# A change to a kernel

A Trainium2 kernel in Tile for eight cores. Each change is traced through the code before it is run; then its result is given, and at the end why.

## The inputs

From the reference program:

~~~python
D_MODEL = 2048
BATCH = 1
SEQ = 512
DEPTH = 1
HEAD_DIM = 128
ATTN_HEADS = 8
ATTN_KV_HEADS = 2
ATTN_WIDTH = ATTN_HEADS * HEAD_DIM
KV_WIDTH = ATTN_KV_HEADS * HEAD_DIM
DN_HEADS = 8
DN_KEY_DIM = 128
DN_VAL_DIM = 128
DN_KEY_WIDTH = DN_HEADS * DN_KEY_DIM
DN_VAL_WIDTH = DN_HEADS * DN_VAL_DIM
MIX_WIDTH = ATTN_WIDTH + DN_VAL_WIDTH
N_DIR = 2
DN_QKV_WIDTH = 2 * DN_KEY_WIDTH + DN_VAL_WIDTH
IN_WIDTH = ATTN_WIDTH + 2 * KV_WIDTH + DN_QKV_WIDTH + DN_VAL_WIDTH + 2 * N_DIR * DN_HEADS
SHORT_CONV = 3
FFN_CONV = 3
D_FF = 5632
GRID_W = 64
ROPE_THETA = 10000.0
Q_BLOCK = 128
DN_CHUNK = 64
NORM_EPS = 1e-6
N_MOD = 6
kernel_name = "hymba_axial_gqa_gated_deltanet_convffn_adaln"
_drawn_inputs = setup_float32
def setup_float32(seed: int = 0) -> dict:
    key = jax.random.key(0)
    ks = jax.random.split(key, 17)
    f32 = jnp.float32
    nrm = lambda k_, shape, s: jax.random.normal(k_, shape, f32) * s
    x = jax.random.normal(ks[0], (BATCH, SEQ, D_MODEL), f32)
    c = jax.random.normal(ks[1], (BATCH, D_MODEL), f32)
    w_ada = nrm(ks[2], (DEPTH, D_MODEL, N_MOD * D_MODEL), D_MODEL ** -0.5)
    b_ada = nrm(ks[3], (DEPTH, N_MOD * D_MODEL), 0.02)
    w_in = nrm(ks[4], (DEPTH, D_MODEL, IN_WIDTH), D_MODEL ** -0.5)
    attn_q_norm = 1.0 + nrm(ks[5], (DEPTH, HEAD_DIM), 0.02)
    attn_k_norm = 1.0 + nrm(ks[6], (DEPTH, HEAD_DIM), 0.02)
    dn_conv_w = nrm(ks[7], (DEPTH, SHORT_CONV, DN_QKV_WIDTH), SHORT_CONV ** -0.5)
    dn_A_log = jnp.log(jax.random.uniform(ks[8], (DEPTH, N_DIR, DN_HEADS), f32, 1.0, 16.0))
    dt = jnp.exp(jax.random.uniform(ks[9], (DEPTH, N_DIR, DN_HEADS), f32,
                                    float(np.log(1e-3)), float(np.log(1e-1))))
    dn_dt_bias = dt + jnp.log(-jnp.expm1(-dt))
    dn_norm_w = 1.0 + nrm(ks[10], (DEPTH, DN_VAL_DIM), 0.02)
    w_out = nrm(ks[11], (DEPTH, MIX_WIDTH, D_MODEL), MIX_WIDTH ** -0.5)
    w_up = nrm(ks[12], (DEPTH, D_MODEL, 2 * D_FF), D_MODEL ** -0.5)
    w_ffn_conv = nrm(ks[13], (DEPTH, FFN_CONV, 2 * D_FF), FFN_CONV ** -0.5)
    b_ffn_conv = nrm(ks[14], (DEPTH, 2 * D_FF), 0.02)
    w_down = nrm(ks[15], (DEPTH, D_FF, D_MODEL), D_FF ** -0.5)
    final_norm = 1.0 + nrm(ks[16], (D_MODEL,), 0.02)
    return {"x": x, "c": c, "w_ada": w_ada, "b_ada": b_ada, "w_in": w_in,
            "attn_q_norm": attn_q_norm, "attn_k_norm": attn_k_norm, "dn_conv_w": dn_conv_w,
            "dn_A_log": dn_A_log, "dn_dt_bias": dn_dt_bias, "dn_norm_w": dn_norm_w,
            "w_out": w_out, "w_up": w_up, "w_ffn_conv": w_ffn_conv, "b_ffn_conv": b_ffn_conv,
            "w_down": w_down, "final_norm": final_norm}
def setup_float32(seed=0):
    import zlib
    import numpy as np
    out = dict(_drawn_inputs(seed))
    spreads = {}
    factors = {'attn_q_norm': 8.0,
     'attn_k_norm': 8.0,
     'dn_norm_w': 7.012,
     'b_ffn_conv': 4.912,
     'final_norm': 2.906}
    for name, (base, spread) in spreads.items():
        noise = np.random.default_rng([zlib.crc32(name.encode()), seed]).standard_normal(out[name].shape)
        drawn = base * np.exp(spread * noise) if base else spread * noise
        out[name] = __import__('jax').numpy.asarray(drawn.astype(out[name].dtype))
    for name, factor in factors.items():
        out[name] = (out[name] * factor).astype(out[name].dtype)
    return out
def setup_inputs():
    return {k: jnp.asarray(v).astype(jnp.bfloat16) for k, v in setup_float32(0).items()}
~~~

## The kernel

This version passes the check below. Parts that the changes do not touch are left out, as marked.

~~~python
import math
import ml_dtypes
import numpy as np
import concourse.bass as bass
from concourse import mybir
AF = mybir.ActivationFunctionType
ALU = mybir.AluOpType
BF = mybir.dt.bfloat16
F32 = mybir.dt.float32
MUL, ADD, SUB, MAX, MIN = ALU.mult, ALU.add, ALU.subtract, ALU.max, ALU.min
P = 128
S = 512
D = 2048
KT = 16
EPS = 1e-6
HD = 128
FW = 704
AW = 1024
KVW = 256
HOFF = KT * 2 * 704 * 2
KB = 1024
UPSEG = ((0, 704, 0), (640, 704, 704), (0, 640, 768))
def upcol(i):
    return i * P if i < 5 else (768 + (i - 5) * P if i < 10 else 640)
def input_shard_spec():
    return {"w_down": (None, ("core_a", "core_b", "hbm"), None)}
def _consts():
    i = np.arange(P)
    k, j = i[:, None], i[None, :]
    blk = 16
    kb, jb = k // blk, j // blk
    c = {}
    c["ident"] = (k == j)
    c["ones"] = np.ones((P, P))
    c["cmF"] = (k > j)
    c["cmB"] = (k < j)
    c["triF"] = (k <= j)
    c["triB"] = (k >= j)
    c["negF"] = np.where(k > j, -30000.0, 0.0)
    c["negB"] = np.where(k < j, -30000.0, 0.0)
    c["bdF"] = (kb == jb) & (k < j)
    c["bdB"] = (kb == jb) & (k > j)
    c["obF"] = kb < jb
    c["obB"] = kb > jb
    rot = np.zeros((P, P))
    for base in (0, 64):
        for a in range(32):
            rot[base + 32 + a, base + a] = -1.0
            rot[base + a, base + 32 + a] = 1.0
    c["rot"] = rot
    c["bsum"] = (k % 16) == (j % 16)
    names = list(c)
    arr = np.concatenate([np.asarray(c[n], np.float32) for n in names], axis=1)
    pos = np.arange(S)
    inv = 10000.0 ** (-np.arange(0, 64, 2, dtype=np.float32) / 64.0)
    ar = (pos // 64).astype(np.float32)[:, None] * inv
    ac = (pos % 64).astype(np.float32)[:, None] * inv
    cosT = np.concatenate([np.cos(ar), np.cos(ar), np.cos(ac), np.cos(ac)], 1).T
    sinT = np.concatenate([np.sin(ar), np.sin(ar), np.sin(ac), np.sin(ac)], 1).T
    sel = np.zeros((P, 2, 32), np.float32)
    for s_ in range(8):
        for q in range(16):
            for e in range(2):
                sel[s_ * 16 + q, e, e * 16 + q] = 1.0
    arr = np.concatenate([arr, cosT, sinT, sel.reshape(P, 64)], axis=1)
    return names, arr.astype(ml_dtypes.bfloat16)
M2K = {"P1": "w1", "Q1": "w2", "OT": "w4", "G1": "w5", "N": "w0", "NT": "w1", "H1": "w2", "NT2": "w3", "N2": "w5",
       "HH": "x0", "zv": "x1", "nw": "x2", "qdec": "x3", "Aq": "x4", "kdec": "x5",
# ... lines 69 to 72 left out
WOFF = {"dk": 84, "dq": 88, "dv": 92, "av": 96, "ak": 100, "aq": 104, "dz": 108, "gt": 112}
SILU, LNEXP = "silu_and_others", "natural_log_exp_and_others"
def kernel(tc, ins, outs):
    nc = tc.nc
    ctx_pools = []
    def pool(name, bufs=1, psum=False):
        g = tc.psum_pool(name=name, bufs=bufs) if psum else tc.sbuf_pool(name=name, bufs=bufs)
        p = g.__enter__()
        ctx_pools.append(g)
        return p
    pid = nc.sync.partition_id()
    vpid = nc.vector.partition_id()
    cst = pool("cst")
    M = pool("M")
# ... lines 87 to 89 left out
    psH = pool("psH", 2, True)
    dn = pool("dn")
    PS = {"mm": psA, "t": psB, "h": psH}
    def mt_(name, shape, off, dt=BF):
        return M.tile(shape, dt, name=name, offset=int(off * KB))
    def mm(out, lhsT, rhs, start=True, stop=True):
        return nc.tensor.matmul(out, lhsT, rhs, start=start, stop=stop)
    NOSYNC = mybir.DependencyInfo(mybir.DependencyClass.NoSync, mybir.DependencyReason.DATA)
    table = {"cur": None, "pre": None, "since": []}
    def use_table(need):
        if table["cur"] == need:
            return
        p = nc.scalar.preload_act_table_set(need)
        for i in table["since"]:
            tc.add_manual_dep(p.ins, i.ins.name, NOSYNC, reason="act table order")
        if table["pre"] is not None:
            tc.add_manual_dep(p.ins, table["pre"].ins.name, NOSYNC, reason="act table order")
        table.update(cur=need, pre=p, since=[])
    def act(out, in_, f, **kw):
        need = {AF.Silu: SILU, AF.Exp: LNEXP, AF.Ln: LNEXP}.get(f)
        if need:
            use_table(need)
        i = nc.scalar.activation(out, in_, f, **kw)
        if need:
            tc.add_manual_dep(i.ins, table["pre"].ins.name, NOSYNC, reason="act table order")
            table["since"].append(i)
        return i
    lastld = [None]
    def load(out, in_):
        i = nc.sync.dma_start(out=out, in_=in_)
        if lastld[0] is not None:
            tc.add_manual_dep(i.ins, lastld[0].ins.name, NOSYNC, reason="load order")
        lastld[0] = i
        return i
    def bankf(tag="mm"):
        return PS[tag].tile([P, S], F32, name=tag, tag=tag)
    def bankh(tag="t"):
        return PS[tag].tile([P, 1024], BF, name=tag, tag=tag)
    V = nc.vector
    G = nc.gpsimd
    flip = [0]
    def evac(out, in_):
        flip[0] ^= 1
        if flip[0]:
            V.tensor_copy(out, in_)
        else:
            act(out, in_, AF.Copy)
    use_table(SILU)
    names, arr = _consts()
    NCONST = arr.shape[1]
    cdram = nc.inline_tensor(arr, name="kconsts")
    ctile = cst.tile([P, NCONST], BF, name="ctile")
    C = {n: ctile[:, i * P:(i + 1) * P] for i, n in enumerate(names)}
    o0 = len(names) * P
    cosT = ctile[:, o0:o0 + S]
    sinT = ctile[:, o0 + S:o0 + 2 * S]
    sel = ctile[:, o0 + 2 * S:o0 + 2 * S + 64].rearrange("p (j m) -> p j m", j=2)
    ident = C["ident"]
    bs16 = C["bsum"][:, 0:16]
    GRP = [list(range(8))]
    modr = cst.tile([32, P], F32, name="modr")
    modg = cst.tile([16, P], F32, name="modg")
    mod2r = cst.tile([48, P], F32, name="mod2r")
    x_in = ins["x"]
    crow = cst.tile([KT, P], BF, name="crow")
    load(crow[:], ins["c"][0].rearrange("(k p) -> k p", p=P))
    nc.scalar.dma_start(out=ctile[:], in_=cdram[:, :])
    apid = nc.scalar.partition_id()
    badaR = cst.tile([6, 256], BF, name="badaR")
    nc.scalar.dma_start(out=badaR[:], in_=ins["b_ada"][0].rearrange("(j r c) -> j r c", j=6, r=8)[:, bass.ds(apid, 1), :].squeeze(1))
    xt = mt_("xt", [P, 4, D], 121)
    for t in range(4):
        load(xt[:, t, :], x_in[0, t * P:(t + 1) * P, :])
    wada_v = ins["w_ada"][0].rearrange("(k p) (j r c) -> p k j r c", p=P, j=6, r=8)
    ada_t = {}
    def load_ada(j, off):
        ada_t[j] = mt_(f"ada{j}", [P, KT, 256], off)
        load(ada_t[j][:], wada_v[:, :, j, bass.ds(pid, 1), :].squeeze(2))
    load_ada(1, 137)
    load_ada(0, 145)
# ... lines 170 to 174 left out
    def load_w(name, base, idx, n=P, after=None):
        t = mt_("w_" + name, [P, KT, n], WOFF[name])
        if after is not None:
            V.tensor_copy(t[0:1, 0, 0:1], after)
        load(t[:], win[:, :, bass.ds(idx * n + base, n)] if idx is not None else win[:, :, base:base + n])
        wq[name] = t
    load_w("gt", G0, None, 32)
    load_w("dk", QKV0 + 1024, pid)
    rowsT = cst.tile([P, P], BF, name="rowsT")
    V.memset(rowsT[:], 0.0)
    load(rowsT[0:9, :], ins["dn_conv_w"][0].rearrange("t (a h c) -> (t a) h c", a=3, h=8)[:, bass.ds(pid, 1), :].squeeze(1))
    load(rowsT[9:10, :], ins["attn_q_norm"][0:1, :])
    load(rowsT[10:11, :], ins["attn_k_norm"][0:1, :])
    dtb = cst.tile([P, 16], BF, name="dtb")
    load(dtb[:], ins["dn_dt_bias"].rearrange("a b c -> a (b c)").to_broadcast([P, 16]))
    alog = cst.tile([P, 16], BF, name="alog")
    load(alog[:], ins["dn_A_log"].rearrange("a b c -> a (b c)").to_broadcast([P, 16]))
    identf = cst.tile([P, P], F32, name="identf")
    V.tensor_copy(identf[:], ident)
    cc_g = tc.collective(replica_groups=GRP, shared_outs=[modr[:], modg[:]], sems=2)
    cc = cc_g.__enter__()
    def allgather(cc, dst, src, pat, sem, acq):
        inc = cc.remote_dma_broadcast_einops(dst, src, remote_sem=sem, repeat=pat)
        cc.wait_inc(sem, inc, acquire=[acq])
    def alltoall(cc, dst, src, pat, sem, acq):
        inc = cc.remote_dma_broadcast_einops(dst, src, remote_sem=sem, rearrange=pat)
        cc.wait_inc(sem, inc, acquire=[acq])
    pt = bankh()
    nc.tensor.transpose(pt[:, 0:KT], crow[:], ident[0:KT, 0:KT])
    cT = cst.tile([P, KT], BF, name="cT")
    act(cT[:], pt[:, 0:KT], AF.Silu)
    use_table(LNEXP)
    pt = bankh()
    nc.tensor.transpose(pt[:, 0:6], badaR[:, 0:128], ident[0:6, 0:6])
    nc.tensor.transpose(pt[:, 6:12], badaR[:, 128:256], ident[0:6, 0:6])
    badaT = cst.tile([P, 12], F32, name="badaT")
    V.tensor_copy(badaT[:], pt[:, 0:12])
    bview = badaT[:].rearrange("p (t j) -> p j t", t=2)
    def mod_send(js, nm, recv, sem, tag):
        n = len(js) * 2
        m = cst.tile([P, n], F32, name=nm)
        ps = PS[tag].tile([P, n], F32, name=tag, tag=tag)
        for a, j in enumerate(js):
            for t in range(2):
                for k in range(KT):
                    mm(ps[:, a * 2 + t:a * 2 + t + 1], ada_t[j][:, k, t * P:(t + 1) * P], cT[:, k:k + 1], k == 0, k == KT - 1)
        for a, j in enumerate(js):
            V.tensor_tensor(m[:, a * 2:a * 2 + 2], ps[:, a * 2:a * 2 + 2], bview[:, j, :], ADD)
        ps = PS[tag].tile([n, P], F32, name=tag, tag=tag)
        nc.tensor.transpose(ps[:], m[:], identf[:])
        mt = cst.tile([n, P], F32, name=nm + "t")
        V.tensor_copy(mt[:], ps[:])
        allgather(cc, recv[:], mt[:], "R f p -> S (R f) p", sem, recv[:])
        return mt
    def mod_recv(n, recv, tag):
        ps = PS[tag].tile([P, 8, n], F32, name=tag, tag=tag)
        nc.tensor.transpose(ps[:].rearrange("p r f -> p (r f)"), recv[:], identf[0:8 * n, 0:8 * n])
        return ps
    ss = cst.tile([P, 4], F32, name="ss")
    rx = cst.tile([P, 4], F32, name="rx")
    hn1 = mt_("hn1", [P, KT, S], 0)
    for t in range(4):
        junk = mt_("junk", [P, D], 24)
        if t % 2 == 0:
            act(junk[:], xt[:, t, :], AF.Square, accum_out=ss[:, t:t + 1])
        else:
            junk2 = mt_("junk2", [P, D], 28)
            V.scalar_tensor_tensor(junk2[:], xt[:, t, :], 1.0, xt[:, t, :], MUL, MUL, accum_out=ss[:, t:t + 1])
        act(rx[:, t:t + 1], ss[:, t:t + 1], AF.Ln, scale=1.0 / D, bias=epsc(nc, cst, EPS))
        act(rx[:, t:t + 1], rx[:, t:t + 1], AF.Exp, scale=-0.5)
        V.tensor_scalar(xt[:, t, :], xt[:, t, :], rx[:, t:t + 1], None, MUL)
        for k2 in range(2):
            pt = bankh("mm")
            for u in range(8):
                k = k2 * 8 + u
                nc.tensor.transpose(pt[:, u * P:(u + 1) * P], xt[:, t, k * P:(k + 1) * P], ident)
            evac(hn1[:, k2 * 8:k2 * 8 + 8, t * P:(t + 1) * P], pt[:].rearrange("p (u c) -> p u c", u=8))
    mod1t = mod_send([1, 0], "mod1", modr, cc.sems[0], "t")
    hold = mod1t[0:1, 0:1]
    load_w("dq", QKV0, pid, after=hold)
    load_w("dv", QKV0 + 2048, pid)
    kvh = pid // 4
    load_w("ak", AW, kvh)
    load_w("aq", 0, pid)
    load_w("av", AW + KVW, kvh)
    load_ada(2, 60)
    wout = mt_("wout", [P, 2, D], 113)
    load(wout[:], ins["w_out"][0].rearrange("(u r p) c -> p u r c", u=2, r=8)[:, :, bass.ds(pid, 1), :].squeeze(2))
    load_w("dz", Z0, pid)
    nwb = cst.tile([P, P], BF, name="nwb")
    load(nwb[:], ins["dn_norm_w"][0:1, :].to_broadcast([P, P]))
    xown = mt_("xown", [64, D], 153)
    xv = x_in[0].rearrange("(t r q) c -> t r q c", t=4, r=8)
    for t in range(4):
        load(xown[t * 16:(t + 1) * 16, :], xv[t, bass.ds(pid, 1), :, :].squeeze(0))
    load_ada(4, 36)
    load_ada(3, 44)
    load_ada(5, 52)
    modp = mod_recv(4, modr, "t")
    sc1 = cst.tile([P, KT], F32, name="sc1")
    sh1 = cst.tile([P, KT], F32, name="sh1")
    V.tensor_scalar(sc1[:].rearrange("p (r t) -> p r t", t=2), modp[:, :, 0:2], 1.0, None, ADD)
    V.tensor_copy(sh1[:].rearrange("p (r t) -> p r t", t=2), modp[:, :, 2:4])
    for k in range(KT):
        V.tensor_scalar(hn1[:, k, :], hn1[:, k, :], sc1[:, k:k + 1], sh1[:, k:k + 1], MUL, ADD)
    pt = bankh()
    nc.tensor.transpose(pt[:, 0:P], rowsT[:], ident)
    vec = cst.tile([P, 12], F32, name="vec")
    V.tensor_copy(vec[:], pt[:, 0:12])
    pj = {}
    def proj(n):
        pj[n] = bankf()
        for k in range(KT):
            mm(pj[n][:], wq[n][:, k, :], hn1[:, k, :], k == 0, k == KT - 1)
    def proj_tok(n):
        pp = bankf()
        for t in range(4):
            for k in range(KT):
                mm(pp[:, t * P:(t + 1) * P], hn1[:, k, t * P:(t + 1) * P], wq[n][:, k, :], k == 0, k == KT - 1)
        return pp
    pg = PS["h"].tile([P, 4, 32], F32, name="h", tag="h")
    for t in range(4):
        for k in range(KT):
            mm(pg[:, t, :], hn1[:, k, t * P:(t + 1) * P], wq["gt"][:, k, :], k == 0, k == KT - 1)
    proj("dk")
    y = mt_("gy", [P, 4, 32], 19, F32)
    V.tensor_scalar(y[:, :, 0:16], pg[:, :, 0:16], -1.0, None, MUL)
    V.tensor_tensor(y[:, :, 16:32], pg[:, :, 16:32], dtb[:].unsqueeze(1).to_broadcast([P, 4, 16]), ADD)
    ya = mt_("gya", [P, 4, 32], 19.5, F32)
    V.scalar_tensor_tensor(ya[:], y[:], -1.0, y[:], MUL, MAX)
    expA = dn.tile([P, 16], F32, name="expA")
# ... lines 306 to 312 left out
    beta = dn.tile([P, 2, 4], F32, name="beta")
    gb = dn.tile([P, 2, 4], BF, name="gb")
# ... lines 315 to 317 left out
    gbf = dn.tile([P, 2, 4], F32, name="gbf")
    V.tensor_copy(gbf[:], gb[:])
    def conv_silu(a, n):
        cw_ = [vec[:, i * 3 + a:i * 3 + a + 1] for i in range(3)]
        tmp = wk.tile([P, S], F32, name="ctmp", tag="ctmp", bufs=3)
        act(tmp[:], pj[n][:], AF.Identity, scale=cw_[1])
        V.scalar_tensor_tensor(tmp[:, 1:S], pj[n][:, 0:S - 1], cw_[0], tmp[:, 1:S], MUL, ADD)
        V.scalar_tensor_tensor(tmp[:, 0:S - 1], pj[n][:, 1:S], cw_[2], tmp[:, 0:S - 1], MUL, ADD)
        o = mt_("sl_" + n, [P, S], 16 + a)
        act(o[:], tmp[:], AF.Silu)
        return o
    def l2n(src, name, off, cadd):
        sq = wk.tile([P, S], BF, name="sq", tag="sq", bufs=2)
        V.tensor_tensor(sq[:], src[:], src[:], MUL)
        pn = bankf("t")
        mm(pn[:], C["ones"], sq[:])
        rr = wk.tile([P, S], F32, name="rr", tag="ctmp", bufs=3)
        act(rr[:], pn[:], AF.Ln, bias=epsc(nc, cst, EPS))
        act(rr[:], rr[:], AF.Exp, scale=-0.5, bias=epsc(nc, cst, cadd))
        o = mt_(name, [P, S], off)
        V.tensor_tensor(o[:], src[:], rr[:], MUL)
        return o
    def m2k(nm):
        where, slot = M2K[nm]
        return mt_(nm, [P, 2, 4, P], {"w": 84, "x": 121}[where] + slot * 2)
    DIRS = ("F", "B")
    OTHER = ("B", "F")
    slk = conv_silu(1, "dk")
    kn = l2n(slk, "kn", 90, 0.0)
    pc = PS["h"].tile([P, 16], F32, name="h", tag="h")
# ... lines 348 to 350 left out
    gct = dn.tile([P, 16], F32, name="gct")
    V.tensor_copy(gct[:], pc[:])
    dif = dn.tile([P, 8], F32, name="dif")
    V.tensor_tensor(dif[:], gct[:, 8:16], gct[:, 0:8], SUB)
    egc = dn.tile([P, 24], F32, name="egc")
    act(egc[:, 0:16], gct[:], AF.Exp)
    act(egc[:, 16:24], dif[:], AF.Exp)
    ET = m2k("ET")
# ... lines 359 to 378 left out
    pt = bankh("h")
# ... lines 380 to 395 left out
    kkb = wk.tile([P, S], BF, name="kkb", tag="xg", bufs=2)
# ... lines 397 to 403 left out
    for d in range(2):
        V.tensor_tensor(G1[:, d], idb, P1[:, d], SUB)
        V.tensor_tensor(OT[:, d], kk4, EOT[:, d], MUL)
    def prod(dst, L, Rr, add=None):
        for d in range(2):
            ps = bankf("t")
# ... lines 410 to 423 left out
    pt = bankh("h")
# ... lines 425 to 441 left out
    pt = bankh("h")
# ... lines 443 to 455 left out
    NN = prod(m2k("N"), OT, G8)
    NT = prod(m2k("NT"), G8, OT)
# ... lines 458 to 464 left out
    HH = prod(m2k("HH"), NT4, H2, add=H2)
# ... lines 466 to 468 left out
    for d in range(2):
        ps = bankf("t")
        for n in range(4):
            mm(ps[:, n * P:(n + 1) * P], zk[:, d, n, :], HH[:, d, n, :])
        o = nw[:, d].rearrange("p n c -> p (n c)")
        if d == 0:
            V.tensor_scalar(o, ps[:], -1.0, None, MUL)
        else:
            act(o, ps[:], AF.Copy, scale=-1.0)
    oF = [bankf("h"), bankf("h")]
    st = [None, None]
    stb = [None, None]
    for step in range(4):
        for d in range(2):
            n = step if d == 0 else 3 - step
            c = slice(n * P, (n + 1) * P)
            pv = PS["t"].tile([P, P], F32, name="t", tag="t")
# ... lines 486 to 488 left out
            vn = dn.tile([P, P], BF, name="vn", tag=f"vn{d}", bufs=2)
            V.tensor_scalar(vn[:], pv[:], beta[:, d, n:n + 1], None, MUL)
            if step < 3:
                pss = PS["t"].tile([P, P], F32, name="t", tag="t")
                mm(pss[:], kdec[:, d, n, :], vn[:])
                nst = dn.tile([P, P], F32, name="st", tag=f"st{d}", bufs=2)
                nsb = dn.tile([P, P], BF, name="stb", tag=f"stb{d}", bufs=2)
                if step == 0:
                    V.tensor_copy(nsb[:], pss[:])
                    act(nst[:], pss[:], AF.Copy)
                else:
                    gl = egc[:, 8 + d * 4 + n:8 + d * 4 + n + 1]
                    V.scalar_tensor_tensor(nsb[:], st[d][:], gl, pss[:], MUL, ADD)
# ... lines 502 to 509 left out
    KA = 7
# ... lines 511 to 513 left out
    ffR = cst.tile([4, 2 * FW], BF, name="ffR")
# ... lines 515 to 520 left out
    fnb = cst.tile([32, 1024], BF, name="fnb")
# ... lines 522 to 525 left out
    for n, gi in (("ak", 10), ("aq", 9)):
        proj(n)
        pp = pj[n]
        sq = wk.tile([P, S], BF, name="sq", tag="sq", bufs=2)
        act(sq[:], pp[:], AF.Square)
        xg = wk.tile([P, S], BF, name="xg", tag="xg", bufs=2)
# ... lines 532 to 534 left out
        rr = wk.tile([P, S], F32, name="rr", tag="ctmp", bufs=3)
        act(rr[:], pn[:], AF.Ln, scale=1.0 / HD, bias=epsc(nc, cst, EPS))
        act(rr[:], rr[:], AF.Exp, scale=-0.5)
        pr = bankf()
        mm(pr[:], C["rot"], xg[:])
        t1 = wk.tile([P, S], F32, name="t1", tag="ctmp", bufs=3)
        V.tensor_tensor(t1[:], pr[:], sinT, MUL)
        t2 = wk.tile([P, S], F32, name="t2", tag="ctmp2", bufs=1)
# ... lines 543 to 547 left out
    av = dn.tile([P, 4, P], BF, name="av")
    act(av[:].rearrange("p n c -> p (n c)"), pav[:], AF.Copy)
    Pm = mt_("Pm", [P, 4, S], 70)
    mx = dn.tile([P, 4], F32, name="mx")
    sm = dn.tile([P, 4], F32, name="sm")
    scl = HD ** -0.5
    for t in range(4):
        ps = bankf()
        mm(ps[:], ro["aq"][:, t * P:(t + 1) * P], ro["ak"][:])
        V.reduce_max(mx[:, t:t + 1], ps[:], axis=mybir.AxisListType.X)
        V.tensor_scalar(mx[:, t:t + 1], mx[:, t:t + 1], -scl, None, MUL)
        act(Pm[:, t, :], ps[:], AF.Exp, scale=scl, bias=mx[:, t:t + 1], accum_out=sm[:, t:t + 1])
        V.reciprocal(sm[:, t:t + 1], sm[:, t:t + 1])
        V.tensor_scalar(Pm[:, t, :], Pm[:, t, :], sm[:, t:t + 1], None, MUL)
    PT = mt_("PT", [P, 4, S], 74)
    for k2 in range(2):
        pt = bankh("mm")
        for u in range(2):
            kb = k2 * 2 + u
            for t in range(4):
                nc.tensor.transpose(pt[:, u * S + t * P:u * S + (t + 1) * P], Pm[:, t, kb * P:(kb + 1) * P], ident)
        evac(PT[:, k2 * 2:k2 * 2 + 2, :].rearrange("p a b -> p (a b)"), pt[:])
    po = bankf()
    for kb in range(4):
        mm(po[:], av[:, kb, :], PT[:, kb, :], kb == 0, kb == 3)
    mixT = [cst.tile([P, S], BF, name=f"mixT{i}") for i in range(2)]
    V.tensor_copy(mixT[0][:], po[:])
    pz = proj_tok("dz")
    zs = dn.tile([P, 4, P], BF, name="zs")
    act(zs[:].rearrange("p t c -> p (t c)"), pz[:], AF.Silu)
    G.tensor_tensor(zs[:], zs[:], nwb[:].unsqueeze(1).to_broadcast([P, 4, P]), MUL)
    use_table(LNEXP)
    mod_send([2], "modg1", modg, cc.sems[1], "mm")
    cc_g.__exit__(None, None, None)
    gp = mod_recv(2, modg, "mm")
    gt1h = cst.tile([P, KT], BF, name="gt1h")
    V.tensor_copy(gt1h[:].rearrange("p (r t) -> p r t", t=2), gp[:])
    def row_bcast(dst, col):
        for q in range(4):
            ps = bankf()
            for u in range(4):
                m = q * 4 + u
                mm(ps[:, u * P:(u + 1) * P], col[:, m:m + 1].to_broadcast([P, P]), ident)
            act(dst[:, q * S:(q + 1) * S], ps[:], AF.Copy)
    gt1b = mt_("gt1b", [P, D], 64)
    row_bcast(gt1b, gt1h)
    for u in range(2):
        V.tensor_tensor(wout[:, u, :], wout[:, u, :], gt1b[:], MUL)
    hT = cst.tile([P, KT, 64], F32, name="hT")
    pt = bankh("mm")
    for m in range(KT):
        nc.tensor.transpose(pt[:, m * 64:(m + 1) * 64], xown[:, m * P:(m + 1) * P], ident[0:64, 0:64])
    V.tensor_copy(hT[:].rearrange("p m t -> p (m t)"), pt[:])
    def out_half(i, cc, fin_, dpos, sems, tags):
        for t in range(4):
            dpo = dpos[t % len(dpos)]()
            for q in range(4):
                ps = bankf(tags[q % len(tags)])
                mm(ps[:], mixT[i][:, t * P:(t + 1) * P], wout[:, i, q * S:(q + 1) * S])
                evac(dpo[:, q * S:(q + 1) * S], ps[:])
            alltoall(cc, fin_[t][:], dpo[:], "R (S q) c -> S (R q) c", sems[t], fin_[t][:])
    def out_reduce(fin_, tag):
        ph = [PS[tag].tile([P, 8, 64], F32, name=tag, tag=tag) for _ in range(2)]
        for t in range(4):
            for m in range(KT):
                mm(ph[m // 8][:, m % 8, t * 16:(t + 1) * 16], fin_[t][:, m * P:(m + 1) * P], bs16)
        for g in range(2):
            V.tensor_tensor(hT[:, g * 8:(g + 1) * 8, :], hT[:, g * 8:(g + 1) * 8, :], ph[g][:], ADD)
    finA = [mt_(f"finA{t}", [P, D], 96 + 4 * t) for t in range(4)]
    with tc.collective(replica_groups=GRP, shared_outs=[mod2r[:], *[f[:] for f in finA]], sems=5) as cc:
        out_half(0, cc, finA, [lambda: mt_("dpoA", [P, D], 78), lambda: mt_("dpoA", [P, D], 60)], cc.sems, ("mm",))
        out_reduce(finA, "mm")
        mod_send([4, 3, 5], "mod2", mod2r, cc.sems[4], "mm")
    mod2p = mod_recv(6, mod2r, "mm")
    m2 = cst.tile([P, 3, KT], F32, name="m2")
    V.tensor_copy(m2[:].rearrange("p a (r t) -> p a r t", t=2), mod2p[:].rearrange("p r (a t) -> p a r t", a=3))
    V.tensor_scalar(m2[:, 0, :], m2[:, 0, :], 1.0, None, ADD)
    sc2, sh2 = m2[:, 0, :], m2[:, 1, :]
    gt2h = cst.tile([P, KT], BF, name="gt2h")
    V.tensor_copy(gt2h[:], m2[:, 2, :])
    gt2b = cst.tile([P, D], BF, name="gt2b")
    row_bcast(gt2b, gt2h)
    wupB = mt_("wupB", [P, KT - KA, 2 * FW], 16 + KA * 2.75)
    for lo, hi, o in UPSEG:
        load(wupB[:, :, o:o + hi - lo], wu_v[:, KA:KT, 0 if o == 0 else 1, bass.ds(pid, 1), lo:hi].squeeze(2))
    ffc = cst.tile([P, 11, 4], F32, name="ffc")
    pt = PS["mm"].tile([P, 11, 4], BF, name="mm", tag="mm")
    for i in range(11):
        nc.tensor.transpose(pt[:, i, :], ffR[:, upcol(i):upcol(i) + P], ident[0:4, 0:4])
    V.tensor_copy(ffc[:], pt[:])
    of = wk.tile([P, S], F32, name="of", tag="ctmp", bufs=3)
    act(of[:], oF[0][:], AF.Copy)
    V.tensor_tensor(of[:], of[:], oF[1][:], ADD)
    so = dn.tile([P, 4], F32, name="so")
    sq = wk.tile([P, S], BF, name="sq", tag="sq", bufs=2)
    for t in range(4):
        act(sq[:, t * P:(t + 1) * P], of[:, t * P:(t + 1) * P], AF.Square, accum_out=so[:, t:t + 1])
    act(so[:], so[:], AF.Ln, scale=1.0 / HD, bias=epsc(nc, cst, EPS))
    act(so[:], so[:], AF.Exp, scale=-0.5)
    mixo = dn.tile([P, 4, P], BF, name="mixo")
    for t in range(4):
        V.scalar_tensor_tensor(mixo[:, t, :], of[:, t * P:(t + 1) * P], so[:, t:t + 1], zs[:, t, :], MUL, MUL)
    pt = bankh("t")
    for t in range(4):
        nc.tensor.transpose(pt[:, t * P:(t + 1) * P], mixo[:, t, :], ident)
    V.tensor_copy(mixT[1][:], pt[:, 0:S])
    finD = [mt_(f"finD{t}", [P, D], 84 + 4 * t if t < 3 else 153) for t in range(4)]
    hnr = [mt_(f"hnr{g}", [P, 8, 8, 64], 8 * g) for g in range(2)]
    with tc.collective(replica_groups=GRP, shared_outs=[*[f[:] for f in finD], *[h[:] for h in hnr]], sems=6) as cc:
        out_half(1, cc, finD, [lambda i=i: mt_("dpoD", [P, D], 60 + 4 * i) for i in range(4)], cc.sems, ("t", "mm"))
        out_reduce(finD, "h")
        hsq = mt_("hsq", [P, KT, 64], 133)
        hs = mt_("hs", [P, KT, 64], 135, F32)
        pn = PS["t"].tile([P, 64], F32, name="t", tag="t")
        for g in range(2):
            gs = slice(g * 8, (g + 1) * 8)
            act(hsq[:, gs, :], hT[:, gs, :], AF.Square)
            V.tensor_tensor(hs[:, gs, :], hT[:, gs, :], sc2[:, gs].unsqueeze(2).to_broadcast([P, 8, 64]), MUL)
        for m in range(KT):
            mm(pn[:], C["ones"], hsq[:, m, :], m == 0, m == KT - 1)
        rh = wk.tile([P, 64], F32, name="rh", tag="rh", bufs=1)
        act(rh[:], pn[:], AF.Ln, scale=1.0 / D, bias=epsc(nc, cst, EPS))
        act(rh[:], rh[:], AF.Exp, scale=-0.5)
        for g in range(2):
            gs = slice(g * 8, (g + 1) * 8)
            V.tensor_tensor(hs[:, gs, :], hs[:, gs, :], rh[:].unsqueeze(1).to_broadcast([P, 8, 64]), MUL)
            hn2 = mt_("hn2", [P, 8, 64], 82 + g)
            V.tensor_tensor(hn2[:], hs[:, gs, :], sh2[:, gs].unsqueeze(2).to_broadcast([P, 8, 64]), ADD)
            allgather(cc, hnr[g][:].rearrange("p r k t -> p r (k t)"), hn2[:].rearrange("p k t -> p (k t)"), "R p f -> S p R f", cc.sems[4 + g], hnr[g][:])
    wdn = mt_("wdn", [P, 6, D], 60)
    load(wdn[:, 0:5, :], ins["w_down"][0][0:640, :].rearrange("(k p) c -> p k c", p=P))
    load(wdn[0:64, 5, :], ins["w_down"][0][640:704, :])
    hb = mt_("hb", [P, 4, 8, 2, 16], 127)
    hT5 = hT[:].rearrange("p (e m) (t q) -> p t m e q", e=2, t=4)
    for t in range(4):
        G.tensor_copy(hb[:, t], hT5[:, t])
    gT = mt_("gT", [P, 6, S], 121)
    tagc = [0]
    TAGS = ("mm", "t", "mm", "t", "mm", "t", "h", "h")
    def nbank():
        tg_ = TAGS[tagc[0] % 8]
        tagc[0] += 1
        return bankf(tg_)
    def up_k(ps, i, k):
        o = ps[:].rearrange("p (t r q) -> p t r q", t=4, r=8)
        w = wupA[:, k] if k < KA else wupB[:, k - KA]
        mm(o, w[:, upcol(i):upcol(i) + P], hnr[k // 8][:, :, k % 8, :].rearrange("p r (t q) -> p t r q", t=4), k == 0, k == KT - 1)
    def conv_tile(ps, i):
        w = [ffc[:, i, a:a + 1] for a in range(4)]
        tmp = wk.tile([P, S], F32, name="ctmp", tag="ctmp", bufs=3)
        act(tmp[:], ps[:], AF.Identity, scale=w[1], bias=w[3])
        V.scalar_tensor_tensor(tmp[:, 1:S], ps[:, 0:S - 1], w[0], tmp[:, 1:S], MUL, ADD)
        V.scalar_tensor_tensor(tmp[:, 0:S - 1], ps[:, 1:S], w[2], tmp[:, 0:S - 1], MUL, ADD)
        return tmp
    ups = {}
    first = (0, 5, 10, 1)
# ... lines 704 to 709 left out
    def up_tile(i):
        if i not in ups:
            ups[i] = nbank()
            for k in range(KT):
                up_k(ups[i], i, k)
        return ups[i]
    for i in (0, 10, 1, 2, 3, 4):
        if i == 10:
            tl = conv_tile(up_tile(10), 10)
            sg = wk.tile([P, S], BF, name="sg", tag="sq", bufs=2)
            act(sg[0:64, :], tl[0:64, :], AF.Silu)
            V.tensor_tensor(gT[0:64, 5, :], sg[0:64, :], tl[64:128, :], MUL)
            continue
        tg_ = conv_tile(up_tile(i), i)
        sg = wk.tile([P, S], BF, name="sg", tag="sq", bufs=2)
        act(sg[:], tg_[:], AF.Silu)
        tv_ = conv_tile(up_tile(5 + i), 5 + i)
        V.tensor_tensor(gT[:, i, :], sg[:], tv_[:], MUL)
    use_table(LNEXP)
    fin = [mt_(f"fin{t}", [P, D], 96 + 4 * t) for t in range(4)]
    gat = [mt_(f"gat{t}", [32, 8, 1024], (16, 32, 0, 141)[t]) for t in range(4)]
    with tc.collective(replica_groups=GRP, shared_outs=[*[f[:] for f in fin], *[g_[:] for g_ in gat]], sems=8) as cc:
        def down(t):
            dpo = mt_("dpo", [P, D], 133 + (t % 2) * 4)
            pss = [bankf(("mm", "t", "mm", "t")[q]) for q in range(4)]
            korder = (0, 5, 1, 2, 3, 4)
            for q in range(4):
                for j, k in enumerate(korder):
                    kp = P if k < 5 else 64
                    mm(pss[q][:], gT[0:kp, k, t * P:(t + 1) * P], wdn[0:kp, k, q * S:(q + 1) * S], j == 0, j == 5)
                V.tensor_tensor(dpo[:, q * S:(q + 1) * S], pss[q][:], gt2b[:, q * S:(q + 1) * S], MUL)
            alltoall(cc, fin[t][:], dpo[:], "R (S q) c -> S (R q) c", cc.sems[t], fin[t][:])
        def finish(t):
            s1 = wk.tile([32, 2], F32, name="s1", tag="s1", bufs=2)
            prs = []
            for u in range(2):
                pr = PS["h"].tile([32, S], F32, name="h", tag="h")
                prs.append(pr)
                for m in range(4):
                    mm(pr[:, m * P:(m + 1) * P], hb[:, t, u * 4 + m].rearrange("p e q -> p (e q)"), ident, m == 0, False)
                for e in range(2):
                    mm(pr[:], sel[:, e, :], fin[t][:, e * 1024 + u * S:e * 1024 + (u + 1) * S], False, e == 1)
                jk = wk.tile([32, S], BF, name="jk", tag="jk", bufs=2)
                act(jk[:], pr[:], AF.Square, accum_out=s1[:, u:u + 1])
            sb = wk.tile([32, 4], BF, name="sb", tag="sb", bufs=2)
            V.tensor_copy(sb[:, 0:2], s1[:])
            V.tensor_tensor(sb[:, 2:4], s1[:], sb[:, 0:2], SUB)
            p1 = PS["t"].tile([32, 1], F32, name="t", tag="t")
            for u in range(4):
                mm(p1[:], C["bsum"][0:32, 0:32], sb[:, u:u + 1], u == 0, u == 3)
            r1 = wk.tile([32, 1], F32, name="r1", tag="r1", bufs=2)
            act(r1[:], p1[:], AF.Ln, scale=1.0 / D, bias=epsc(nc, cst, EPS)[0:32, :])
            act(r1[:], r1[:], AF.Exp, scale=-0.5)
            ob = mt_("ob", [32, 1024], 129 + (t % 2) * 2)
            for u in range(2):
                V.scalar_tensor_tensor(ob[:, u * S:(u + 1) * S], prs[u][:], r1[:], fnb[:, u * S:(u + 1) * S], MUL, MUL)
            gt = gat[t][:]
            allgather(cc, gt, ob[:], "R p f -> S p R f", cc.sems[4 + t], gt)
            ov = outs[0][0, t * P:(t + 1) * P, :].rearrange("(r q) (e c) -> e q r c", r=8, e=2)
            for e in range(2):
                eng = nc.sync if e == 0 else nc.scalar
                eng.dma_start(out=ov[e], in_=gat[t][e * 16:(e + 1) * 16])
        down(0)
        down(1)
        finish(0)
        down(2)
        finish(1)
        down(3)
        finish(2)
        finish(3)
    for g in reversed(ctx_pools):
        g.__exit__(None, None, None)
_EPS = {}
def epsc(nc, cst, val):
    key = (id(nc), val)
    if key not in _EPS:
        t = cst.tile([P, 1], F32, name=f"eps{len(_EPS)}")
        nc.vector.memset(t[:], val)
        _EPS[key] = t
    return _EPS[key][:]
~~~

## The check

Each version is built for the chip and then run in the instruction-level simulator with its race detector on. The run must end, and the outputs must be finite and agree with the reference within bounds. A version can fail by a data race, a semaphore race, a deadlock, NaN or inf, wrong values, a read of memory that it has not written, or a refusal by the build. The simulator fills memory that was never written with NaN and refuses most reads of bytes that still belong to an earlier tile. Tile gives a tile its slot at its first write; tiles of one tag take their slots in the order in which the code first writes them, while other ready work may be reordered; a deadlock over slots is found when the kernel is built. The race detector takes semaphore waits and drains, with what follows from them, as order. Queue order serves between TensorE's matmuls and transposes, except in the row-tile case below; on another engine it does not order a compute instruction's write after an earlier compute instruction's read, whatever the distance. It also counts as data races, when nothing orders them, two engines on one PSUM bank and 32-partition quadrant, reads included; two matmuls from different row tiles of one tiling mode into one bank and quadrant; and two Pool instructions in which different Q7 cores both read or both write the same 16 partitions, the cores being counted from each operand's start partition. Most reads of SBUF or PSUM bytes last written under another tensor's name are refused, padding included.

## Change 1, to the kernel above

~~~diff
--- before.py
+++ after.py
@@ -62,7 +62,7 @@
         for q in range(16):
             for e in range(2):
                 sel[s_ * 16 + q, e, e * 16 + q] = 1.0
-    arr = np.concatenate([arr, cosT, sinT, sel.reshape(P, 64)], axis=1)
+    arr = np.concatenate([arr, sel.reshape(P, 64), cosT, sinT], axis=1)
     return names, arr.astype(ml_dtypes.bfloat16)
 M2K = {"P1": "w1", "Q1": "w2", "OT": "w4", "G1": "w5", "N": "w0", "NT": "w1", "H1": "w2", "NT2": "w3", "N2": "w5",
        "HH": "x0", "zv": "x1", "nw": "x2", "qdec": "x3", "Aq": "x4", "kdec": "x5",
@@ -138,13 +138,15 @@
     names, arr = _consts()
     NCONST = arr.shape[1]
     cdram = nc.inline_tensor(arr, name="kconsts")
-    ctile = cst.tile([P, NCONST], BF, name="ctile")
+    ctile = cst.tile([P, len(names) * P + 64], BF, name="ctile")
     C = {n: ctile[:, i * P:(i + 1) * P] for i, n in enumerate(names)}
     o0 = len(names) * P
-    cosT = ctile[:, o0:o0 + S]
-    sinT = ctile[:, o0 + S:o0 + 2 * S]
-    sel = ctile[:, o0 + 2 * S:o0 + 2 * S + 64].rearrange("p (j m) -> p j m", j=2)
-    ident = C["ident"]
+    sel = ctile[:, o0:o0 + 64].rearrange("p (j m) -> p j m", j=2)
+    o1 = o0 + 64
+    rope = cst.tile([P, 2 * S], BF, name="rope")
+    cosT, sinT = rope[:, 0:S], rope[:, S:2 * S]
+    identt = cst.tile([P, P], BF, name="identt")
+    ident = identt[:]
     bs16 = C["bsum"][:, 0:16]
     GRP = [list(range(8))]
     modr = cst.tile([32, P], F32, name="modr")
@@ -153,7 +155,7 @@
     x_in = ins["x"]
     crow = cst.tile([KT, P], BF, name="crow")
     load(crow[:], ins["c"][0].rearrange("(k p) -> k p", p=P))
-    nc.scalar.dma_start(out=ctile[:], in_=cdram[:, :])
+    nc.scalar.dma_start(out=identt[:], in_=cdram[:, 0:P])
     apid = nc.scalar.partition_id()
     badaR = cst.tile([6, 256], BF, name="badaR")
     nc.scalar.dma_start(out=badaR[:], in_=ins["b_ada"][0].rearrange("(j r c) -> j r c", j=6, r=8)[:, bass.ds(apid, 1), :].squeeze(1))
@@ -180,6 +182,7 @@
         wq[name] = t
     load_w("gt", G0, None, 32)
     load_w("dk", QKV0 + 1024, pid)
+    load(ctile[:], cdram[:, 0:o1])
     rowsT = cst.tile([P, P], BF, name="rowsT")
     V.memset(rowsT[:], 0.0)
     load(rowsT[0:9, :], ins["dn_conv_w"][0].rearrange("t (a h c) -> (t a) h c", a=3, h=8)[:, bass.ds(pid, 1), :].squeeze(1))
@@ -191,7 +194,7 @@
     load(alog[:], ins["dn_A_log"].rearrange("a b c -> a (b c)").to_broadcast([P, 16]))
     identf = cst.tile([P, P], F32, name="identf")
     V.tensor_copy(identf[:], ident)
-    cc_g = tc.collective(replica_groups=GRP, shared_outs=[modr[:], modg[:]], sems=2)
+    cc_g = tc.collective(replica_groups=GRP, shared_outs=[modr[:], modg[:], mod2r[:]], sems=3)
     cc = cc_g.__enter__()
     def allgather(cc, dst, src, pat, sem, acq):
         inc = cc.remote_dma_broadcast_einops(dst, src, remote_sem=sem, repeat=pat)
@@ -230,17 +233,17 @@
         ps = PS[tag].tile([P, 8, n], F32, name=tag, tag=tag)
         nc.tensor.transpose(ps[:].rearrange("p r f -> p (r f)"), recv[:], identf[0:8 * n, 0:8 * n])
         return ps
-    ss = cst.tile([P, 4], F32, name="ss")
+    ss = cst.tile([P, 8], F32, name="ss")
     rx = cst.tile([P, 4], F32, name="rx")
     hn1 = mt_("hn1", [P, KT, S], 0)
+    HX = 1152
     for t in range(4):
         junk = mt_("junk", [P, D], 24)
-        if t % 2 == 0:
-            act(junk[:], xt[:, t, :], AF.Square, accum_out=ss[:, t:t + 1])
-        else:
-            junk2 = mt_("junk2", [P, D], 28)
-            V.scalar_tensor_tensor(junk2[:], xt[:, t, :], 1.0, xt[:, t, :], MUL, MUL, accum_out=ss[:, t:t + 1])
-        act(rx[:, t:t + 1], ss[:, t:t + 1], AF.Ln, scale=1.0 / D, bias=epsc(nc, cst, EPS))
+        act(junk[:, 0:HX], xt[:, t, 0:HX], AF.Square, accum_out=ss[:, 2 * t:2 * t + 1])
+        junk2 = mt_("junk2", [P, D], 28)
+        V.scalar_tensor_tensor(junk2[:, HX:D], xt[:, t, HX:D], 1.0, xt[:, t, HX:D], MUL, MUL, accum_out=ss[:, 2 * t + 1:2 * t + 2])
+        V.tensor_tensor(rx[:, t:t + 1], ss[:, 2 * t:2 * t + 1], ss[:, 2 * t + 1:2 * t + 2], ADD)
+        act(rx[:, t:t + 1], rx[:, t:t + 1], AF.Ln, scale=1.0 / D, bias=epsc(nc, cst, EPS))
         act(rx[:, t:t + 1], rx[:, t:t + 1], AF.Exp, scale=-0.5)
         V.tensor_scalar(xt[:, t, :], xt[:, t, :], rx[:, t:t + 1], None, MUL)
         for k2 in range(2):
@@ -254,6 +257,7 @@
     load_w("dq", QKV0, pid, after=hold)
     load_w("dv", QKV0 + 2048, pid)
     kvh = pid // 4
+    load(rope[:], cdram[:, o1:o1 + 2 * S])
     load_w("ak", AW, kvh)
     load_w("aq", 0, pid)
     load_w("av", AW + KVW, kvh)
@@ -263,7 +267,7 @@
     load_w("dz", Z0, pid)
     nwb = cst.tile([P, P], BF, name="nwb")
     load(nwb[:], ins["dn_norm_w"][0:1, :].to_broadcast([P, P]))
-    xown = mt_("xown", [64, D], 153)
+    xown = mt_("xown", [64, D], 64)
     xv = x_in[0].rearrange("(t r q) c -> t r q c", t=4, r=8)
     for t in range(4):
         load(xown[t * 16:(t + 1) * 16, :], xv[t, bass.ds(pid, 1), :, :].squeeze(0))
@@ -276,7 +280,10 @@
     V.tensor_scalar(sc1[:].rearrange("p (r t) -> p r t", t=2), modp[:, :, 0:2], 1.0, None, ADD)
     V.tensor_copy(sh1[:].rearrange("p (r t) -> p r t", t=2), modp[:, :, 2:4])
     for k in range(KT):
-        V.tensor_scalar(hn1[:, k, :], hn1[:, k, :], sc1[:, k:k + 1], sh1[:, k:k + 1], MUL, ADD)
+        if k % 3 == 1:
+            act(hn1[:, k, :], hn1[:, k, :], AF.Identity, scale=sc1[:, k:k + 1], bias=sh1[:, k:k + 1])
+        else:
+            V.tensor_scalar(hn1[:, k, :], hn1[:, k, :], sc1[:, k:k + 1], sh1[:, k:k + 1], MUL, ADD)
     pt = bankh()
     nc.tensor.transpose(pt[:, 0:P], rowsT[:], ident)
     vec = cst.tile([P, 12], F32, name="vec")
@@ -475,6 +482,37 @@
             V.tensor_scalar(o, ps[:], -1.0, None, MUL)
         else:
             act(o, ps[:], AF.Copy, scale=-1.0)
+    mod_send([2], "modg1", modg, cc.sems[1], "h")
+    gp = mod_recv(2, modg, "h")
+    gt1h = cst.tile([P, KT], BF, name="gt1h")
+    V.tensor_copy(gt1h[:].rearrange("p (r t) -> p r t", t=2), gp[:])
+    def row_bcast(dst, col):
+        for q in range(4):
+            ps = bankf("h")
+            for u in range(4):
+                m = q * 4 + u
+                mm(ps[:, u * P:(u + 1) * P], col[:, m:m + 1].to_broadcast([P, P]), ident)
+            act(dst[:, q * S:(q + 1) * S], ps[:], AF.Copy)
+    gt1b = mt_("gt1b", [P, D], 64)
+    row_bcast(gt1b, gt1h)
+    for u in range(2):
+        V.tensor_tensor(wout[:, u, :], wout[:, u, :], gt1b[:], MUL)
+    hT = cst.tile([P, KT, 64], F32, name="hT")
+    pt = bankh("h")
+    for m in range(KT):
+        nc.tensor.transpose(pt[:, m * 64:(m + 1) * 64], xown[:, m * P:(m + 1) * P], ident[0:64, 0:64])
+    V.tensor_copy(hT[:].rearrange("p m t -> p (m t)"), pt[:])
+    mod_send([4, 3, 5], "mod2", mod2r, cc.sems[2], "h")
+    cc_g.__exit__(None, None, None)
+    mod2p = mod_recv(6, mod2r, "h")
+    m2 = cst.tile([P, 3, KT], F32, name="m2")
+    V.tensor_copy(m2[:].rearrange("p a (r t) -> p a r t", t=2), mod2p[:].rearrange("p r (a t) -> p a r t", a=3))
+    V.tensor_scalar(m2[:, 0, :], m2[:, 0, :], 1.0, None, ADD)
+    sc2, sh2 = m2[:, 0, :], m2[:, 1, :]
+    gt2h = cst.tile([P, KT], BF, name="gt2h")
+    V.tensor_copy(gt2h[:], m2[:, 2, :])
+    gt2b = cst.tile([P, D], BF, name="gt2b")
+    row_bcast(gt2b, gt2h)
     oF = [bankf("h"), bankf("h")]
     st = [None, None]
     stb = [None, None]
@@ -577,27 +615,11 @@
     act(zs[:].rearrange("p t c -> p (t c)"), pz[:], AF.Silu)
     G.tensor_tensor(zs[:], zs[:], nwb[:].unsqueeze(1).to_broadcast([P, 4, P]), MUL)
     use_table(LNEXP)
-    mod_send([2], "modg1", modg, cc.sems[1], "mm")
-    cc_g.__exit__(None, None, None)
-    gp = mod_recv(2, modg, "mm")
-    gt1h = cst.tile([P, KT], BF, name="gt1h")
-    V.tensor_copy(gt1h[:].rearrange("p (r t) -> p r t", t=2), gp[:])
-    def row_bcast(dst, col):
-        for q in range(4):
-            ps = bankf()
-            for u in range(4):
-                m = q * 4 + u
-                mm(ps[:, u * P:(u + 1) * P], col[:, m:m + 1].to_broadcast([P, P]), ident)
-            act(dst[:, q * S:(q + 1) * S], ps[:], AF.Copy)
-    gt1b = mt_("gt1b", [P, D], 64)
-    row_bcast(gt1b, gt1h)
-    for u in range(2):
-        V.tensor_tensor(wout[:, u, :], wout[:, u, :], gt1b[:], MUL)
-    hT = cst.tile([P, KT, 64], F32, name="hT")
-    pt = bankh("mm")
-    for m in range(KT):
-        nc.tensor.transpose(pt[:, m * 64:(m + 1) * 64], xown[:, m * P:(m + 1) * P], ident[0:64, 0:64])
-    V.tensor_copy(hT[:].rearrange("p m t -> p (m t)"), pt[:])
+    ffc = cst.tile([P, 11, 4], F32, name="ffc")
+    pt = PS["mm"].tile([P, 11, 4], BF, name="mm", tag="mm")
+    for i in range(11):
+        nc.tensor.transpose(pt[:, i, :], ffR[:, upcol(i):upcol(i) + P], ident[0:4, 0:4])
+    V.tensor_copy(ffc[:], pt[:])
     def out_half(i, cc, fin_, dpos, sems, tags):
         for t in range(4):
             dpo = dpos[t % len(dpos)]()
@@ -614,27 +636,12 @@
         for g in range(2):
             V.tensor_tensor(hT[:, g * 8:(g + 1) * 8, :], hT[:, g * 8:(g + 1) * 8, :], ph[g][:], ADD)
     finA = [mt_(f"finA{t}", [P, D], 96 + 4 * t) for t in range(4)]
-    with tc.collective(replica_groups=GRP, shared_outs=[mod2r[:], *[f[:] for f in finA]], sems=5) as cc:
+    with tc.collective(replica_groups=GRP, shared_outs=[f[:] for f in finA], sems=4) as cc:
         out_half(0, cc, finA, [lambda: mt_("dpoA", [P, D], 78), lambda: mt_("dpoA", [P, D], 60)], cc.sems, ("mm",))
         out_reduce(finA, "mm")
-        mod_send([4, 3, 5], "mod2", mod2r, cc.sems[4], "mm")
-    mod2p = mod_recv(6, mod2r, "mm")
-    m2 = cst.tile([P, 3, KT], F32, name="m2")
-    V.tensor_copy(m2[:].rearrange("p a (r t) -> p a r t", t=2), mod2p[:].rearrange("p r (a t) -> p a r t", a=3))
-    V.tensor_scalar(m2[:, 0, :], m2[:, 0, :], 1.0, None, ADD)
-    sc2, sh2 = m2[:, 0, :], m2[:, 1, :]
-    gt2h = cst.tile([P, KT], BF, name="gt2h")
-    V.tensor_copy(gt2h[:], m2[:, 2, :])
-    gt2b = cst.tile([P, D], BF, name="gt2b")
-    row_bcast(gt2b, gt2h)
     wupB = mt_("wupB", [P, KT - KA, 2 * FW], 16 + KA * 2.75)
     for lo, hi, o in UPSEG:
         load(wupB[:, :, o:o + hi - lo], wu_v[:, KA:KT, 0 if o == 0 else 1, bass.ds(pid, 1), lo:hi].squeeze(2))
-    ffc = cst.tile([P, 11, 4], F32, name="ffc")
-    pt = PS["mm"].tile([P, 11, 4], BF, name="mm", tag="mm")
-    for i in range(11):
-        nc.tensor.transpose(pt[:, i, :], ffR[:, upcol(i):upcol(i) + P], ident[0:4, 0:4])
-    V.tensor_copy(ffc[:], pt[:])
     of = wk.tile([P, S], F32, name="of", tag="ctmp", bufs=3)
     act(of[:], oF[0][:], AF.Copy)
     V.tensor_tensor(of[:], of[:], oF[1][:], ADD)
@@ -677,11 +684,13 @@
     wdn = mt_("wdn", [P, 6, D], 60)
     load(wdn[:, 0:5, :], ins["w_down"][0][0:640, :].rearrange("(k p) c -> p k c", p=P))
     load(wdn[0:64, 5, :], ins["w_down"][0][640:704, :])
+    G.memset(wdn[64:128, 5, :], 0.0)
     hb = mt_("hb", [P, 4, 8, 2, 16], 127)
     hT5 = hT[:].rearrange("p (e m) (t q) -> p t m e q", e=2, t=4)
     for t in range(4):
         G.tensor_copy(hb[:, t], hT5[:, t])
     gT = mt_("gT", [P, 6, S], 121)
+    G.memset(gT[64:128, 5, :], 0.0)
     tagc = [0]
     TAGS = ("mm", "t", "mm", "t", "mm", "t", "h", "h")
     def nbank():
@@ -726,6 +735,8 @@
         tv_ = conv_tile(up_tile(5 + i), 5 + i)
         V.tensor_tensor(gT[:, i, :], sg[:], tv_[:], MUL)
     use_table(LNEXP)
+    for k in (0, 5, 1, 2, 3, 4):
+        V.tensor_tensor(wdn[:, k, :], wdn[:, k, :], gt2b[:], MUL)
     fin = [mt_(f"fin{t}", [P, D], 96 + 4 * t) for t in range(4)]
     gat = [mt_(f"gat{t}", [32, 8, 1024], (16, 32, 0, 141)[t]) for t in range(4)]
     with tc.collective(replica_groups=GRP, shared_outs=[*[f[:] for f in fin], *[g_[:] for g_ in gat]], sems=8) as cc:
@@ -735,15 +746,15 @@
             korder = (0, 5, 1, 2, 3, 4)
             for q in range(4):
                 for j, k in enumerate(korder):
-                    kp = P if k < 5 else 64
-                    mm(pss[q][:], gT[0:kp, k, t * P:(t + 1) * P], wdn[0:kp, k, q * S:(q + 1) * S], j == 0, j == 5)
-                V.tensor_tensor(dpo[:, q * S:(q + 1) * S], pss[q][:], gt2b[:, q * S:(q + 1) * S], MUL)
+                    mm(pss[q][:], gT[:, k, t * P:(t + 1) * P], wdn[:, k, q * S:(q + 1) * S], j == 0, j == 5)
+                evac(dpo[:, q * S:(q + 1) * S], pss[q][:])
             alltoall(cc, fin[t][:], dpo[:], "R (S q) c -> S (R q) c", cc.sems[t], fin[t][:])
         def finish(t):
             s1 = wk.tile([32, 2], F32, name="s1", tag="s1", bufs=2)
             prs = []
             for u in range(2):
-                pr = PS["h"].tile([32, S], F32, name="h", tag="h")
+                htag = "mm" if t == 3 else "h"
+                pr = PS[htag].tile([32, S], F32, name=htag, tag=htag)
                 prs.append(pr)
                 for m in range(4):
                     mm(pr[:, m * P:(m + 1) * P], hb[:, t, u * 4 + m].rearrange("p e q -> p (e q)"), ident, m == 0, False)
@@ -763,6 +774,8 @@
             ob = mt_("ob", [32, 1024], 129 + (t % 2) * 2)
             for u in range(2):
                 V.scalar_tensor_tensor(ob[:, u * S:(u + 1) * S], prs[u][:], r1[:], fnb[:, u * S:(u + 1) * S], MUL, MUL)
+            return ob
+        def gather(t, ob):
             gt = gat[t][:]
             allgather(cc, gt, ob[:], "R p f -> S p R f", cc.sems[4 + t], gt)
             ov = outs[0][0, t * P:(t + 1) * P, :].rearrange("(r q) (e c) -> e q r c", r=8, e=2)
@@ -771,12 +784,16 @@
                 eng.dma_start(out=ov[e], in_=gat[t][e * 16:(e + 1) * 16])
         down(0)
         down(1)
-        finish(0)
+        ob0 = finish(0)
         down(2)
-        finish(1)
+        gather(0, ob0)
+        ob1 = finish(1)
         down(3)
-        finish(2)
-        finish(3)
+        gather(1, ob1)
+        ob2 = finish(2)
+        gather(2, ob2)
+        ob3 = finish(3)
+        gather(3, ob3)
     for g in reversed(ctx_pools):
         g.__exit__(None, None, None)
 _EPS = {}
~~~

### Trace

1. The hunks in order.
- `_consts`: column order becomes matrices, `sel` (64), cos, sin.
- `ctile` shrinks to `len(names)*P+64` columns. New tiles `rope` [128,1024] and `identt` [128,128] are added. The scalar queue loads `identt`; `load` brings in `ctile` after `w_dk`, and `rope` after `w_dv`.
- The first collective takes `mod2r` and three semaphores.
- `ss` grows to 8 columns; each token tile's square sum is split at HX=1152 between ScalarE and VectorE.
- `xown` moves from offset 153 to 64 in pool M.
- The `hn1` modulation is split over two engines.
- The `gt1`, `xown`-transpose and `mod2` blocks move before `oF`, into tag "h".
- `ffc` moves up; the second collective loses `mod2r` and one semaphore.
- `wdn` and `gT` get zeroed half-tiles; `gt2b` is folded into `wdn`; `down` uses K=128 and `evac`.
- `finish` splits off `gather`; t=3 takes its two accumulators from "mm".

2. Constants. With o0 = 16*128 or whatever `len(names)*P` is, `sel` sits at o0..o0+64 and o1 = o0+64. `load(ctile[:], cdram[:, 0:o1])` matches the tile width, and `cdram[:, o1:o1 + 2 * S]` yields cos then sin, matching `rope[:, 0:S], rope[:, S:2 * S]`. `identt` takes columns 0..127, and "ident" is the first name. The first readers of `bs16`, `C["ones"]` and `sel` come after the `ctile` load in code, so the data dependency holds them. This closes.

3. Norm. Columns 2t and 2t+1 of `ss` are both written before the ADD, with halves 0:1152 and 1152:2048. `junk2[:, HX:D]` is never read. The ADD has two SBUF inputs starting at partition 0. The values are unchanged.

4. Modulation. For k=1,4,7,10,13 the `act` computes scale*in+bias, the same as MUL then ADD. Per-partition scale and bias are legal for ScalarE. It closes.

5. Offsets in pool M around `xown`. `mt_` multiplies by 1024. `load_ada(2, 60)` creates `ada2` as [P, 16, 256] in bf16: 16*256*2 = 8192 bytes, so 60..68 KiB. Its neighbours confirm the size: `ada4` 36..44, `ada3` 44..52, `ada5` 52..60. `xown = mt_("xown", [64, D], 64)` has 2048*2 = 4096 bytes, so 64..68 KiB. It therefore covers the upper half (k=8..15) of `ada2`. `gt1b = mt_("gt1b", [P, D], 64)` also takes 64..68 KiB. Three tiles thus claim the same bytes; before the change `xown` was at 153..157, away from both.

6. Is `ada2` finished when `xown` is loaded? Code order is `load_ada(2, 60)`, then `wout`, `dz`, `nwb`, `xown`. The reader of `ada2` is `mod_send([2], "modg1", modg, cc.sems[1], "h")`, much later, through `ada_t[j][:, k, t * P:(t + 1) * P]`. A tile's release depends on all its accessors, so the first write of `xown` has to wait until those 32 matmuls are done. Does that alone lock? `mod_send([2])` needs `cT`, `badaT`, `identf`, `ada2` and an "h" bank. The printed loads `dk`, `dq`, `dv`, `rope`, `ak`, `aq`, `av` all precede `xown` in the `load order` chain. The loads behind it are `ada4`, `ada3`, `ada5` and later ones; `mod_send([2])` uses none of them. So `xown` is merely late.

7. Is `xown` finished when `gt1b` is written? Code order is: `row_bcast(gt1b, gt1h)`, then the two `wout` multiplies, then `hT`, then `pt = bankh("h")`, then 16 transposes reading `xown[:, m * P:(m + 1) * P]`. So `xown` is read after `gt1b` is written, on the same 64..68 KiB. In the old code that order was harmless, since `xown` lay elsewhere.

8. Which of the two gets the bytes first? Once `ada2` is released, the `xown` DMA is ready and earlier in the code. The first `act(dst[:, q * S:(q + 1) * S], ps[:], AF.Copy)` into `gt1b` still needs the evacuation of `mod_send([2])`, the all-gather into `modg`, `mod_recv` and four matmuls. `xown` takes the range, and `gt1b` must wait for the release of `xown`, i.e. for the 16 transposes.

9. Can the transposes run ahead of `row_bcast`? They need `pt`, a tile of tag "h", and `psH` is `pool("psH", 2, True)`: two slots. Tiles of one tag are first written in code order. By hand:
- q=0: the matmuls fill h slot 0; the `act` to `gt1b` waits for `xown`'s release.
- q=1: the matmuls fill h slot 1; the same wait holds.
- q=2: needs an h slot; both are held by unevacuated banks.
- q=3: behind q=2.
- `pt`: behind q=3.
So the transposes wait for `pt`, `pt` waits for the `row_bcast` banks, these wait for `gt1b`, `gt1b` waits for `xown`'s release, and that waits for the transposes. The cycle is closed and no schedule after step 8 breaks it. It is a cycle over slots, which the build finds.

10. Would the reverse allocation escape? If `gt1b` took the range before `xown`, the multiplies would release it and `xown` could load after. Step 8 shows that `xown` is both earlier and ready earlier, so that path is unlikely. If instead the placement were overwritten without waiting for later readers, `mod_send([2])` would read `ada2` bytes last written as `xown`, on partitions 0..63, and the read would be refused. Either way `ada2`, `xown` and `gt1b` cannot all be served in the written order.

11. The other moved blocks. `mod_send([4, 3, 5])` reads `ada4`, `ada3`, `ada5`, which are loaded behind `xown`; they would come in time once `xown` loads. `cc.sems[2]` exists with `sems=3`, and `cc_g.__exit__` follows the third send. `oF` takes both h banks only after `row_bcast(gt2b, gt2h)`. These close apart from the cycle.

12. The tail. `wdn[64:128, 5, :]` and `gT[64:128, 5, :]` are zeroed by GpSimd in SBUF, which is legal, so the K=128 matmul adds zeros. Scaling `wdn` columns by `gt2b` equals scaling the product; the rounding to bf16 is small. `finish` for t=3 uses "mm" after the pss banks of `down(3)` are evacuated. `ob` at 129 and 131 KiB alternates, and `gather(0, ob0)` is issued before `finish(2)` reuses 129. These close.

13. Ranking. The one fault is the new offset of `xown`. By the release rule it forms a cycle with `gt1b` and the two-slot tag "h", met at build. A refused read of stale bytes is the second candidate, if overlapping placements did not wait for release. The forecast is a deadlock.

Verdict before the run: it deadlocks (chance of passing: 4 in 100).

### Result

The version deadlocked.

~~~text
concourse.bass_interp.DeadlockException: Deadlock detected!
Tile gt1b_1018 (needed by I-1024, InstActivation from kernel.py::112) is waiting for a slot of tag 'offset=65536 bytes=4096 bufs=1 align_bytes=32' of pool 'M' (bufs=1); all of that tag's slots are held by xown_382.
Tile h_1031 (needed by I-1032, InstMatmult from kernel.py::96) is waiting for a slot of tag 'h' (without tag= or offset=, a tile's tag is its name) of pool 'psH' (bufs=2); all of that tag's slots are held by h_1019, h_1025.
Tile gT_1927 (needed by I-1928, InstMemset from kernel.py::693) is waiting for a slot of tag 'offset=123904 bytes=6144 bufs=1 align_bytes=32' of pool 'M' (bufs=1); live tiles on the bytes of that tag's free slots: HH_919, nw_960, zv_934.
Tile vn_1256 (needed by I-1257, InstTensorScalarPtr from kernel.py::528) is waiting for a slot of tag 'vn0' of pool 'dn' (bufs=2); all of that tag's slots are held by vn_1207, vn_1230.
Tile wupB_1720 (needed by I-1721, InstDMACopy from kernel.py::119) is waiting for a slot of tag 'offset=36096 bytes=25344 bufs=1 align_bytes=32' of pool 'M' (bufs=1); live tiles on the bytes of that tag's free slots: ada3_389, ada4_387, ada5_391.
If the tiles on a line above must be live at the same time, raise bufs= for their tag or give some of them another tag.
If tiles on the same bytes must be live at the same time, give one of them other bytes, for example with offset= or a larger ring window.
Core 0, ins I-1033, InstMatmult from kernel.py::96 deadlocked waiting for instruction I-1032, InstMatmult from kernel.py::96 to start in instruction I-1033
Core 0, ins I-1034, InstMatmult from kernel.py::96 deadlocked waiting for instruction I-1033, InstMatmult from kernel.py::96 to start in instruction I-1034
Core 0, ins I-1036, InstActivation from kernel.py::112 deadlocked waiting for instruction I-1035, InstMatmult from kernel.py::96 to complete in instruction I-1036
[cut]
~~~

## Why change 1 failed

Another version passed the same check. Against the failing version:

~~~diff
--- before.py
+++ after.py
@@ -267,7 +267,7 @@
     load_w("dz", Z0, pid)
     nwb = cst.tile([P, P], BF, name="nwb")
     load(nwb[:], ins["dn_norm_w"][0:1, :].to_broadcast([P, P]))
-    xown = mt_("xown", [64, D], 64)
+    xown = mt_("xown", [64, D], 80)
     xv = x_in[0].rearrange("(t r q) c -> t r q c", t=4, r=8)
     for t in range(4):
         load(xown[t * 16:(t + 1) * 16, :], xv[t, bass.ds(pid, 1), :, :].squeeze(0))
@@ -482,6 +482,11 @@
             V.tensor_scalar(o, ps[:], -1.0, None, MUL)
         else:
             act(o, ps[:], AF.Copy, scale=-1.0)
+    hT = cst.tile([P, KT, 64], F32, name="hT")
+    pt = bankh("h")
+    for m in range(KT):
+        nc.tensor.transpose(pt[:, m * 64:(m + 1) * 64], xown[:, m * P:(m + 1) * P], ident[0:64, 0:64])
+    V.tensor_copy(hT[:].rearrange("p m t -> p (m t)"), pt[:])
     mod_send([2], "modg1", modg, cc.sems[1], "h")
     gp = mod_recv(2, modg, "h")
     gt1h = cst.tile([P, KT], BF, name="gt1h")
@@ -493,15 +498,10 @@
                 m = q * 4 + u
                 mm(ps[:, u * P:(u + 1) * P], col[:, m:m + 1].to_broadcast([P, P]), ident)
             act(dst[:, q * S:(q + 1) * S], ps[:], AF.Copy)
-    gt1b = mt_("gt1b", [P, D], 64)
+    gt1b = mt_("gt1b", [P, D], 68)
     row_bcast(gt1b, gt1h)
     for u in range(2):
         V.tensor_tensor(wout[:, u, :], wout[:, u, :], gt1b[:], MUL)
-    hT = cst.tile([P, KT, 64], F32, name="hT")
-    pt = bankh("h")
-    for m in range(KT):
-        nc.tensor.transpose(pt[:, m * 64:(m + 1) * 64], xown[:, m * P:(m + 1) * P], ident[0:64, 0:64])
-    V.tensor_copy(hT[:].rearrange("p m t -> p (m t)"), pt[:])
     mod_send([4, 3, 5], "mod2", mod2r, cc.sems[2], "h")
     cc_g.__exit__(None, None, None)
     mod2p = mod_recv(6, mod2r, "h")
~~~

The change moves `xown` to `mt_("xown", [64, D], 64)`, the same bytes (offset 65536, 4096 bytes) as `gt1b = mt_("gt1b", [P, D], 64)`. Both therefore share one slot, which `xown_382` holds. In the changed code `row_bcast(gt1b, gt1h)` stands before the only readers of `xown`, the 16 transposes.

The cycle: `act(dst[:, q * S:(q + 1) * S], ps[:], AF.Copy)` (I-1024) needs `gt1b`, which waits for `xown` to be released. Its release needs the transposes. These need `pt = bankh("h")`, whose first write comes after the `bankf("h")` banks of `row_bcast`. Banks q=0 and q=1 (`h_1019`, `h_1025`) fill both slots of `psH` without being evacuated, so `h_1031` for q=2 gets none, and `pt` stands behind it. The deciding rule is that a tile keeps its slot until its last accessor, and tiles of one tag are first written in code order.

In the earlier kernel `gt1b` also preceded the transposes, but `xown` lay at 153.

The repair cures it: the transposes now come before `row_bcast`, so `xown` is released first, and `xown` goes to 80 and `gt1b` to 68. By the same rules the separate offsets alone would break this cycle (not run). The move alone would not be enough: with `xown` still at 64, its load waits for the release of `ada2` (60..68 KiB), whose reader `mod_send([2], ...)` would then take its "h" bank behind the `pt` of the transposes, which need `xown` (not run).

On a chip. The build stops while the instructions are being ordered, so no program exists and nothing reaches a chip.

The trace in hindsight. Steps 7 to 9 decided it: shared bytes, readers placed after the second writer, two "h" slots; the message names the same `gt1b`, `xown` and "h" tiles.

False: the 16 in step 2's "16*128 or whatever"; `names` counts 14 entries, so o0 = 1792, without effect. The offsets of step 5 hold. Step 9's "no schedule after step 8 breaks it" stands.

Step 10's doubt is settled: `xown_382` got the bytes first, and placement waited instead of giving a refused read. The `gT`, `vn` and `wupB` lines of the message are likely consequences of the same cycle. Step 12 is borne out: the version that passed keeps those lines.

To carry over. When a tile is moved to a fixed offset that another tile uses, check that no reader of whichever tile is written first in code order depends on the other tile's first write, and that no such reader needs a slot of a tag held by work waiting on that write.
